# A change to a kernel

A Trainium2 kernel in Tile. Each change is traced through the code before it is run; then its result is given, and at the end why.

## The inputs

From the reference program:

~~~python
D_MODEL = 1024
BATCH = 1
SEQ = 256
DEPTH = 2
CHUNK = 64
HEAD_DIM = 64
N_HEADS_ATTN = 8
N_IDX_HEADS = 4
IDX_DIM = 64
TOPK_MAX = 256
Q_BLOCK = 64
N_HEADS_RET = 4
N_HEADS_MLSTM = 4
CONV_WIDTH = 4
ROPE_THETA = 10000.0
N_EXPERTS = 16
N_GROUPS = 4
EXPERTS_PER_GROUP = N_EXPERTS // N_GROUPS
TOP_K_EXPERTS = 2
D_FF_EXPERT = 256
LN_EPS = 1e-5
MIX_ATTN = N_HEADS_ATTN * HEAD_DIM
MIX_RET = N_HEADS_RET * HEAD_DIM
MIX_MLSTM = N_HEADS_MLSTM * HEAD_DIM
D_MIX = MIX_ATTN + MIX_RET + MIX_MLSTM
DEEPNORM_ALPHA = (2.0 * DEPTH) ** 0.25
DEEPNORM_BETA = (8.0 * DEPTH) ** -0.25
SPLIT_SIZES = (
    MIX_ATTN, MIX_ATTN, MIX_ATTN,
    N_IDX_HEADS * IDX_DIM, IDX_DIM, N_IDX_HEADS,
    MIX_RET, MIX_RET, MIX_RET, MIX_RET,
    MIX_MLSTM, MIX_MLSTM, MIX_MLSTM, MIX_MLSTM,
    N_HEADS_MLSTM, N_HEADS_MLSTM,
)
IN_PROJ_WIDTH = sum(SPLIT_SIZES)
SPLIT_OFFSETS = tuple(int(v) for v in np.cumsum((0,) + SPLIT_SIZES)[:-1])
SPLIT_POINTS = SPLIT_OFFSETS[1:]
BLOCK = 128
def setup_inputs(seed=0):
    out = dict(first_inputs(seed))
    for name, value in second_inputs(seed + 1).items():
        if name != "x":
            out[name + "_2"] = value
    return out
def setup_inputs(seed=0):
    import zlib
    import numpy as np
    out = dict(_drawn_inputs(seed))
    spreads = {}
    factors = {'i_bias': 64.0,
     'conv_b': 4.193,
     'lam_k1_2': 5.04,
     'lam_q2_2': 3.417,
     'lam_k2_2': 3.135,
     'gmlp_ln_b_2': 5.255,
     'swa_sinks_2': 4.212,
     'g_ple_gate_2': 4.403}
    for name, (base, spread) in spreads.items():
        noise = np.random.default_rng([zlib.crc32(name.encode()), seed]).standard_normal(out[name].shape)
        drawn = base * np.exp(spread * noise) if base else spread * noise
        out[name] = __import__('jax').numpy.asarray(drawn.astype(out[name].dtype))
    for name, factor in factors.items():
        out[name] = (out[name] * factor).astype(out[name].dtype)
    return out
~~~

## The kernel

This version passes the check below. Parts that the changes do not touch are left out, as marked.

~~~python
import math
from contextlib import ExitStack
import numpy as np
import concourse.bass as bass
import concourse.tile as tile
from concourse import mybir
F32 = mybir.dt.float32
F32R = mybir.dt.float32r
BF = mybir.dt.bfloat16
I32 = mybir.dt.int32
AF = mybir.ActivationFunctionType
OP = mybir.AluOpType
AX = mybir.AxisListType
PSUM = bass.MemoryType.PSUM
ET = mybir.EngineType
D = 1024
ALPHA = (2.0 * 2) ** 0.25
LN_EPS = 1e-5
RMS_EPS = 1e-6
BIG = 1e30
MAGIC = 12582912.0
def host_constants():
    half = 32
    inv = (10000.0 ** (-np.arange(half) / half)).astype(np.float32)
    lg = np.log1p(-(2.0 ** (-5.0 - np.arange(4))))
# ... lines 26 to 32 left out
    ident = np.eye(128)
    lower = np.where(q[:, None] > q[None, :], -BIG, 0.0)
    before = (q[:, None] < q[None, :]).astype(np.float64)
# ... lines 36 to 43 left out
    sl = np.concatenate([-slopes[6:] * math.sqrt(32.0), -slopes[:6] * 8.0]).astype(f)
# ... lines 45 to 53 left out
class Build:
    def __init__(self, tc, A, out, es, stop=None):
        self.tc, self.nc, self.A, self.out, self.es, self.stop = tc, tc.nc, A, out, es, stop
        self.cst = self.pool("cst")
        self.wp = self.pool("wp")
        self.b4p = self.pool("b4")
        self.sm = self.pool("sm", bufs=2)
        self.ps = self.pool("ps", space=PSUM)
        self.WF, self.WH = 4, 3
        self.NB4 = 13
    def pool(self, name, bufs=1, es=None, **k):
        return (es or self.es).enter_context(self.tc.tile_pool(name=name, bufs=bufs, **k))
    def b4(self, shape, dt=F32):
        return self.b4p.tile(shape, dt, name="b4", bufs=self.NB4)
    def mm(self, shape=(128, 512)):
        return self.ps.tile(list(shape), F32, name="mm", bufs=4)
    def tp(self, shape=(128, 4, 128)):
        return self.ps.tile(list(shape), F32, name="tp", bufs=2)
    def sc(self, shape=(128, 512)):
        return self.ps.tile(list(shape), F32, name="sc", bufs=2)
    def small(self, shape, dt=F32, name="s", bufs=2):
        return self.sm.tile(shape, dt, name=name, bufs=bufs)
    def piece(self, parts, n=2048, gain=None):
        nc = self.nc
        wf = self.wp.tile([128, 2048], F32, name="wf", bufs=self.WF)
        for view, src in parts:
            nc.sync.dma_start(view(wf), src)
        wh = self.wp.tile([128, 2048], F32R, name="wh", bufs=self.WH)
        wl = self.wp.tile([128, 2048], F32R, name="wl", bufs=self.WH)
        if gain is None:
            h = n // 2
            for s in (slice(0, h), slice(h, n)):
                nc.scalar.copy(wh[:, s], wf[:, s])
                nc.vector.tensor_tensor(wl[:, s], wf[:, s], wh[:, s], OP.subtract)
        else:
            h = n // 4
            for k in range(4):
                s = slice(k * h, (k + 1) * h)
                g = gain[:, k:k + 1]
                nc.scalar.activation(wh[:, s], wf[:, s], AF.Copy, scale=g)
                nc.vector.scalar_tensor_tensor(wl[:, s], wf[:, s], g, wh[:, s], op0=OP.mult, op1=OP.subtract)
        return wh, wl
    def cols(self, w, k0, ranges, gain=None):
        n = sum(i[1] for i in ranges)
        parts = []
        o = 0
        for c0, m in ranges:
            src = w[k0 * 128:(k0 + 4) * 128, c0:c0 + m].rearrange("(k p) n -> p k n", p=128)
# ... lines 102 to 106 left out
    def rows(self, w, r0):
        src = w[r0:r0 + 256].rearrange("(k p) n -> p k n", p=128)
        a, b = self.piece([(lambda wf: wf.rearrange("p (k n) -> p k n", k=2), src)])
        return a.rearrange("p (k n) -> p k n", k=2), b.rearrange("p (k n) -> p k n", k=2)
    def mm3(self, o, xh, xl, wh, wl, start, stop):
        m = self.nc.tensor.matmul
        m(o, xh, wh, start=start, stop=False)
        m(o, xh, wl, start=False, stop=False)
        m(o, xl, wh, start=False, stop=stop)
    def split(self, h, l, src):
        self.nc.scalar.copy(h, src)
        self.nc.vector.tensor_tensor(l, src, h, OP.subtract)
    def rsqrt(self, v, n, eps, scale=1.0, keep=None):
        nc = self.nc
        c = 64.0 / 9.0
        w = self.small([128, n], name="rs_v")
        nc.vector.tensor_scalar(w, v, scale * c, eps * c, op0=OP.mult, op1=OP.add)
        z = self.small([128, n], I32, name="rs_z")
        nc.vector.tensor_scalar(z, w.bitcast(I32), -0.5, float(0x5F3759DF), op0=OP.mult, op1=OP.add)
        y = z.bitcast(F32)
        h = self.small([128, n], name="rs_h")
        nc.vector.tensor_scalar(h, w, -4.5 / 64.0, None, op0=OP.mult)
        t = self.small([128, n], name="rs_t")
        y1 = self.small([128, n], name="rs_y1")
        r = self.small([128, n], name=keep or "rs_y", bufs=4)
        def yyw(y, w):
            if n == 1:
                nc.vector.scalar_tensor_tensor(t, y, y, w, op0=OP.mult, op1=OP.mult)
            else:
                nc.vector.tensor_tensor(t, y, y, OP.mult)
                nc.vector.tensor_tensor(t, t, w, OP.mult)
        yyw(y, w)
        nc.vector.scalar_tensor_tensor(t, t, -10.0 / 3.0, t, op0=OP.add, op1=OP.mult)
        nc.vector.scalar_tensor_tensor(y1, t, 5.0, y, op0=OP.add, op1=OP.mult)
        yyw(y1, h)
        nc.vector.scalar_tensor_tensor(r, t, 1.5, y1, op0=OP.add, op1=OP.mult)
        return r
    def bcast(self, vec):
        v = self.b4([128, D])
        self.nc.gpsimd.dma_start(v, vec[None, :].to_broadcast([128, D]))
        return v
# ... lines 148 to 156 stand in the diff
        nc.vector.tensor_copy(self.lower, sq[:, 128:256])
        self.before = c.tile([128, 128], BF, name="before")
        nc.vector.tensor_copy(self.before, sq[:, 256:384])
        self.onesb = c.tile([128, 128], BF, name="onesb")
        nc.vector.memset(self.onesb, 1.0)
        self.ones = c.tile([128, 128], F32, name="ones")
        nc.vector.memset(self.ones, 1.0)
        self.krow = c.tile([128, 160], F32, name="krow")
        nc.sync.dma_start(self.krow, A["k_row"])
        self.xs = [self.b4([128, D]) for _ in range(2)]
        rows = self.b4([20, D])
        r = 0
        self.vrow = {}
        for name in ("c", "ln_mix_g", "ln_mix_b", "ln_ffn_g", "ln_ffn_b", "g_pre_mix_2",
# ... lines 171 to 182 left out
        self.vt = c.tile([128, 8, 20], F32, name="vt")
# ... lines 184 to 194 left out
        for l in range(2):
            self.mt.append(c.tile([128, 12, 4], F32, name=f"mt{l}"))
# ... lines 197 to 199 left out
        nc, A, c = self.nc, self.A, self.cst
# ... lines 201 to 234 left out
    def ada(self, n):
        nc, A = self.nc, self.A
        for _ in range(n):
            if not self.ada_todo:
                return
            l, r, k0 = self.ada_todo.pop(0)
            cs = slice(2048 * r, 2048 * (r + 1))
            if k0 == 0:
                self.ada_row = self.cst.tile([128, 512], F32, name="adarow")
# ... lines 244 to 247 left out
            for k in (k0, k0 + 1):
                wf = self.wp.tile([128, 2048], F32, name="wf", bufs=self.WF)
# ... lines 250 to 260 left out
    def gain(self, l, which):
        nc = self.nc
        m = self.mt[l].rearrange("p c b -> p (c b)")
        o = 24 * which + 16
        g = self.b4([128, D])
        for q in range(2):
            p = self.sc()
            for j in range(4):
                k = 4 * q + j
                dg = self.small([128, 128], name="diag", bufs=2)
                nc.vector.tensor_scalar(dg, self.ident, m[:, o + k:o + k + 1], None, op0=OP.mult)
                nc.tensor.matmul(p[:, j * 128:(j + 1) * 128], self.ones, dg)
            nc.scalar.activation(g[:, 512 * q:512 * q + 512], p, AF.Identity, bias=1.0)
        return g
    def mod(self, l, which, gname, bname, gl):
# ... lines 276 to 279 left out
        G = self.cst.tile([128, 8], F32, name="G", bufs=2)
        B = self.cst.tile([128, 8], F32, name="B", bufs=2)
        if gname is None:
            nc.vector.tensor_scalar(G, scl, 1.0, None, op0=OP.add)
            nc.vector.tensor_copy(B, sh)
        else:
            gv = self.vt[:, :, self.vrow[gname] + gl]
            bv = self.vt[:, :, self.vrow[bname] + gl]
            nc.vector.scalar_tensor_tensor(G, scl, 1.0, gv, op0=OP.add, op1=OP.mult)
# ... lines 289 to 299 stand in the diff
                k = 4 * q + j
# ... lines 301 to 315 stand in the diff
        for t in range(2):
            hh, hl = hs[t][-2:]
            ps = self.mm()
            for k in range(8):
                wh, wl = pieces[k // 4]
                self.mm3(ps[:, :n], hh[:, k], hl[:, k], wh[:, k % 4], wl[:, k % 4], k == 0, k == 7)
            use(t, ps)
        self.ada(self.ada_rate)
    def rope(self, x, nh, t, o):
        nc = self.nc
        a = self.mp.tile([128, nh, 64], F32, name="ra")
        b = self.mp.tile([128, nh, 64], F32, name="rb")
        xv = x.rearrange("p (h s d) -> p h s d", s=2, d=32)
        cb = self.cos[:, t].rearrange("p (s d) -> p s d", s=2)[:, None].to_broadcast([128, nh, 2, 32])
        sb = self.sin[:, t].rearrange("p (s d) -> p s d", s=2)[:, None].to_broadcast([128, nh, 2, 32])
# ... lines 331 to 345 left out
    def mix1(self, l, hs):
        nc, A = self.nc, self.A
        w = A["w_in"][l]
        with ExitStack() as es:
            mp = self.mp = self.pool(f"mix1_{l}", es=es, reuse_waits="tile")
# ... lines 351 to 491 left out
        tps = self.tp([128, n, 2, 128])
# ... lines 493 to 526 left out
        sq = T([128, 2, 256], "y512", bufs=2)
# ... lines 528 to 551 left out
    def mlstm(self, l, qk, mv, so, g, T):
# ... lines 553 to 557 left out
        S = lambda name: self.small([128, 2, 4], name=name)
# ... lines 559 to 597 left out
        for h in range(4):
# ... lines 599 to 611 left out
            nc.tensor.matmul(np_[0][:, h], sd[:, 0:128], mv[:, 0, h])
            nc.tensor.matmul(np_[1][:, h], sd[:, 128:256], mv[:, 0, h], start=True, stop=False)
            nc.tensor.matmul(np_[1][:, h], sd[:, 256:384], mv[:, 1, h], start=False, stop=True)
        y = T([128, 2, 256], "y512", bufs=2)
        for t in range(2):
            den = self.small([128, 4], name="den")
            nc.scalar.activation(den, np_[t][:, :, 64], AF.Abs)
            nc.vector.tensor_tensor(den, den, em[:, t], OP.max)
            nc.vector.reciprocal(den, den)
            nc.vector.tensor_scalar(den, den, 0.5, None, op0=OP.mult)
            yv = y[:, t].rearrange("p (h d) -> p h d", h=4)
            nc.vector.tensor_tensor(yv, np_[t][:, :, 0:64], den[:, :, None].to_broadcast([128, 4, 64]), OP.mult)
# ... lines 624 to 647 stand in the diff
            G, B = self.mod(l, 0, None, None, 0)
# ... lines 649 to 681 stand in the diff
            sc = S([128, 2, 16], "m_sc")
            nc.scalar.activation(sc, lt, AF.Exp, scale=-1.0)
# ... lines 684 to 710 stand in the diff
            nc.tensor.matmul(rk[:, 0], self.before, ogb[:, 0])
            nc.tensor.matmul(rk[:, 1], self.onesb, ogb[:, 0], start=True, stop=False)
            nc.tensor.matmul(rk[:, 1], self.before, ogb[:, 1], start=False, stop=True)
# ... lines 714 to 720 stand in the diff
            for t in range(2):
# ... lines 722 to 733 stand in the diff
            for t in range(2):
                nc.vector.tensor_scalar(gt[:, t], gt[:, t], gsum[:, t:t + 1], None, op0=OP.mult)
            cnt = S([128, 4], "m_cnt")
            nc.vector.tensor_copy(cnt, rk[:, 2])
# ... lines 738 to 763 stand in the diff
                    nc.tensor.matmul(gsp[:, g], P[t].bitcast(F32)[:, g * 128:(g + 1) * 128],
                                     gt[:, t, 4 * g:4 * g + 4], start=t == 0, stop=t == 1)
            gsl = S([128, 4, 4], "m_gsl")
            nc.vector.tensor_copy(gsl, gsp)
            PT = T([128, 4, 256], "PT", F32R)
            for g in range(0, 4, 2):
                tps = self.tp([128, 2, 2, 128])
                for i in range(2):
# ... lines 772 to 787 stand in the diff
                sl = T([128, 256], "sl", bufs=2)
# ... lines 789 to 828 stand in the diff
                gp5 = self.sc([128, 4])
                for t in range(2):
# ... lines 831 to 870 stand in the diff
        kd = self.b4([128, D])
        nc.sync.dma_start(kd, A["k_dist"])
        self.dist = c.tile([128, 2, 2, 256], F32R, name="dist")
        nc.scalar.copy(self.dist.rearrange("p a t k -> p (a t k)"), kd)
        self.junk = c.tile([128, 512], BF, name="junk")
        self.gsub = c.tile([128, 2, 64], F32, name="gsub")
        nc.gpsimd.dma_start(self.gsub, A["g_diff_sub_2"][None].to_broadcast([128, 2, 64]))
        self.sink = c.tile([128, 2, 6], F32, name="sink")
        nc.gpsimd.dma_start(self.sink, A["swa_sinks_2"][None].to_broadcast([128, 2, 6]))
        lv = c.tile([128, 4, 64], F32, name="lv")
        for i, n in enumerate(("lam_q1_2", "lam_k1_2", "lam_q2_2", "lam_k2_2")):
            nc.gpsimd.dma_start(lv[:, i].rearrange("p (l d) -> p l d", l=2), A[n][None].to_broadcast([128, 2, 32]))
        pr = self.small([128, 2, 64], name="lampr")
        nc.vector.tensor_tensor(pr, lv[:, 0:4:2], lv[:, 1:4:2], OP.mult)
        ls = self.small([128, 4], name="lamsum")
        nc.vector.tensor_reduce(ls, pr.rearrange("p i (l d) -> p (i l) d", l=2), AX.X, OP.add)
# ... lines 887 to 899 stand in the diff
        hl = self.b4([128, 8, 128], F32R)
        for q in range(2):
            t = self.tp()
            for j in range(4):
                k = 4 * q + j
# ... lines 905 to 917 stand in the diff
        for c in range(2):
            nc.scalar.activation(self.junk, y[c], AF.Square, accum_out=ss[:, c:c + 1])
        o = self.b4([128, D])
        for c in range(2):
            s = slice(512 * c, 512 * c + 512)
            nc.vector.tensor_tensor(o[:, s], y[c], g[:, s], OP.mult)
        s1 = self.small([128, 1], name="ar_s1")
        nc.vector.tensor_tensor(s1, ss[:, 0:1], ss[:, 1:2], OP.add)
        r = self.rsqrt(s1, 1, RMS_EPS, scale=half * half / D)
        if half != 1.0:
            nc.vector.tensor_scalar(r, r, half, None, op0=OP.mult)
        for c in range(2):
            s = slice(512 * c, 512 * c + 512)
            nc.vector.scalar_tensor_tensor(o[:, s], o[:, s], r, x[:, s], op0=OP.mult, op1=OP.add)
        return self.enter(o) if enter else o
    def mix2(self, l, x):
        nc, A = self.nc, self.A
        w = A["w_in_2"][l]
        hs = x
        G = self.vt[:, :, self.vrow["g_pre_mix_2"] + l]
        rr = [i[1] for i in x]
        with ExitStack() as es:
            mp = self.mp = self.pool(f"mix2_{l}", es=es, reuse_waits="tile")
# ... lines 941 to 976 left out
            def diff_head(h):
                PT = T([128, 2, 256], "PT", bufs=2)
                tps = self.tp([128, 2, 2, 128])
                sc = 32.0 ** -0.5
                dg = slope(h)
                for t in range(2):
# ... lines 983 to 988 left out
                    P = T([128, 2, 256], "P", bufs=2)
# ... lines 990 to 1103 left out
        sq = self.b4([128, 2, 384])
        nc.scalar.activation(sq, ya, AF.Square)
        ss = self.small([128, 12], name="yass")
# ... lines 1107 to 1137 left out
        ps = [[self.mm() for _ in range(2)] for _ in range(2)]
        pieces = {}
# ... lines 1140 to 1155 left out
        nc, A = self.nc, self.A
        pt = self.b4([128, 2, 256])
        nc.gpsimd.dma_start(pt, A["p_2"][l, 0].rearrange("(t p) d -> p t d", p=128))
        ph = self.b4([128, 2, 2, 256], F32R)
        tps = self.tp([128, 2, 2, 128])
# ... lines 1161 to 1164 left out
        wh, wl = self.rows(A["w_ple_up_2"][l], 0)
# ... lines 1166 to 1175 left out
    def ffn(self, l, x):
        nc, A = self.nc, self.A
        hs = x
        G = self.vt[:, :, self.vrow["g_pre_ffn_2"] + l]
        w1, w2 = A["w_ffn_in_2"][l], A["w_ffn_out_2"][l]
        with ExitStack() as es:
            mp = self.pool(f"ffn_{l}", es=es, reuse_waits="tile")
# ... lines 1183 to 1185 left out
            def up(j):
                fh, fl = T([128, 2, 256], "fh", F32R, 2), T([128, 2, 256], "fl", F32R, 2)
                pieces = [self.cols(w1, 4 * i, [(256 * j, 256), (2816 + 256 * j, 256)], G) for i in range(2)]
                for t in range(2):
# ... lines 1190 to 1198 left out
                    tps = self.tp([128, 2, 128])
# ... lines 1200 to 1204 left out
            def down(j, fh, fl):
                wh, wl = self.rows(w2, 256 * j)
                for t in range(2):
                    s = slice(t * 128, (t + 1) * 128)
                    for kk in range(2):
                        for c in range(2):
                            cs = slice(512 * c, 512 * c + 512)
                            self.mm3(acc[t][c], fh[:, kk, s], fl[:, kk, s], wh[:, kk, cs], wl[:, kk, cs],
                                     j == 0 and kk == 0, j == 10 and kk == 1)
# ... lines 1214 to 1223 left out
    def ple(self, l, x, e):
        nc, A = self.nc, self.A
        hs = x
        G = self.vt[:, :, self.vrow["g_ple_gate_2"] + l]
# ... lines 1228 to 1233 left out
        for c in range(2):
            cs = slice(512 * c, 512 * c + 512)
# ... lines 1236 to 1241 left out
    def block2(self, l, x):
        A = self.A
        ps = self.mix2(l, x)
        g = self.bcast(A["g_post_mix_2"][l])
        x = [self.add_rms(ps[t], g, x[t][0]) for t in range(2)]
        x, e = self.ffn(l, x)
        return self.ple(l, x, e)
    def late_consts(self):
        nc, A, c = self.nc, self.A, self.cst
# ... lines 1251 to 1254 left out
        nc.gpsimd.dma_start(self.ib, A["i_bias"][None].to_broadcast([128, 2, 4]))
        nc.gpsimd.dma_start(self.fb, A["f_bias"][None].to_broadcast([128, 2, 4]))
        self.wr = c.tile([128, 8, 16], F32, name="wr")
        nc.gpsimd.dma_start(self.wr, A["w_router"].rearrange("(k p) n -> p k n", p=128))
        self.br = c.tile([128, 16], F32, name="br")
        nc.gpsimd.dma_start(self.br, A["b_router"][None].to_broadcast([128, 16]))
# ... lines 1261 to 1263 left out
        for h in range(4):
            nc.vector.tensor_scalar(self.negsel[:, h], self.ones[0:4], self.ident[0:4, h:h + 1], -1.0,
                                    op0=OP.mult, op1=OP.mult)
    def run(self):
        self.consts()
        self.rope_tables()
# ... lines 1270 to 1288 stand in the diff
        'ln_mix_g', 'ln_mix_b', 'w_router', 'b_router', 'w_gate', 'w_up', 'w_down', 'ln_ffn_g', 'ln_ffn_b',
        'p_2', 'g_pre_mix_2', 'w_in_2', 'lam_q1_2', 'lam_k1_2', 'lam_q2_2', 'lam_k2_2', 'g_diff_sub_2',
        'gmlp_ln_g_2', 'gmlp_ln_b_2', 'w_spatial_2', 'b_spatial_2', 'swa_sinks_2', 'w_out_2', 'g_post_mix_2',
        'g_pre_ffn_2', 'w_ffn_in_2', 'w_ffn_out_2', 'g_post_ffn_2', 'w_ple_up_2', 'w_ple_gate_2',
        'g_ple_gate_2', 'g_ple_post_2']
def kernel(**inputs):
# ... lines 1295 to 1297 left out
    arrays, A = {}, {}
    data = {n: np.ascontiguousarray(inputs[n]) for n in _INS}
    data.update(host_constants())
    for name, a in data.items():
        arrays[f"in_{name}_dram"] = a
        A[name] = nc.dram_tensor(f"in_{name}_dram", a.shape, mybir.dt.from_np(a.dtype), kind="ExternalInput").ap()
# ... lines 1304 to 1308 left out
~~~

## The check

Each version is built for the chip and then run in the instruction-level simulator with its race detector on. The run must end, and the outputs must be finite and agree with the reference within bounds. A version can fail by a data race, a semaphore race, a deadlock, NaN or inf, wrong values, a read of memory that it has not written, or a refusal by the build. The simulator fills memory that was never written with NaN and refuses most reads of bytes that still belong to an earlier tile. Tile gives a tile its slot at its first write; tiles of one tag take their slots in the order in which the code first writes them, while other ready work may be reordered; a deadlock over slots is found when the kernel is built.

## Change 1, to the kernel above

~~~diff
--- before.py
+++ after.py
@@ -148,9 +148,11 @@
     def consts(self):
         nc, A = self.nc, self.A
         c = self.cst
-        sq = c.tile([128, 384], F32, name="sq")
+        sq = self.b4([128, 384])
         nc.sync.dma_start(sq, A["k_sq"])
-        self.ident = sq[:, :128]
+        self.identr = c.tile([128, 128], F32R, name="identr")
+        self.ident = self.identr.bitcast(F32)
+        nc.vector.tensor_copy(self.identr, sq[:, :128])
         self.identb = c.tile([128, 128], BF, name="identb")
         nc.vector.tensor_copy(self.identb, sq[:, :128])
         self.lower = c.tile([128, 128], BF, name="lower")
@@ -289,11 +291,11 @@
             nc.vector.scalar_tensor_tensor(B, scl, 1.0, bv, op0=OP.add, op1=OP.mult)
             nc.vector.tensor_tensor(B, B, sh, OP.add)
         return G, B
-    def make_h(self, src, G, B, split=True):
+    def make_h(self, src, G, B):
         nc = self.nc
         h32 = self.b4([128, 8, 128])
-        hh = self.b4([128, 8, 128], F32R) if split else None
-        hl = self.b4([128, 8, 128], F32R) if split else None
+        hh = self.b4([128, 8, 128], F32R)
+        hl = self.b4([128, 8, 128], F32R)
         for q in range(2):
             t = self.tp()
             for j in range(4):
@@ -301,15 +303,11 @@
                 nc.tensor.transpose(t[:, j], src[:, k * 128:(k + 1) * 128], self.ident)
             for j in range(4):
                 k = 4 * q + j
-                if B is None:
-                    nc.vector.tensor_scalar(h32[:, k], t[:, j], G[:, k:k + 1], None, op0=OP.mult)
-                else:
-                    nc.vector.tensor_scalar(h32[:, k], t[:, j], G[:, k:k + 1], B[:, k:k + 1],
-                                            op0=OP.mult, op1=OP.add)
-            if split:
-                s = slice(4 * q, 4 * q + 4)
-                self.split(hh[:, s], hl[:, s], h32[:, s])
-        return h32, hh, hl
+                nc.scalar.activation(h32[:, k], t[:, j], AF.Identity, bias=B[:, k:k + 1], scale=G[:, k:k + 1])
+            s = slice(4 * q, 4 * q + 4)
+            nc.vector.tensor_copy(hh[:, s], h32[:, s])
+            nc.vector.tensor_tensor(hl[:, s], h32[:, s], hh[:, s], OP.subtract)
+        return hh, hl
     def proj(self, hs, w, ranges, use, gain=None):
         n = sum(i[1] for i in ranges)
         pieces = [self.cols(w, 0, ranges, gain), self.cols(w, 4, ranges, gain)]
@@ -624,24 +622,42 @@
         nc.vector.scalar_tensor_tensor(y, so, 1.0, y, op0=OP.add, op1=OP.mult)
         self.head_norm(y, T)
         return y
-    def resid_ln(self, t, ps, gB, x, g, b):
+    def affine(self, xn, g, b):
+        nc = self.nc
+        o = self.b4([128, D])
+        for c in range(2):
+            s = slice(512 * c, 512 * c + 512)
+            nc.vector.tensor_tensor(o[:, s], xn[:, s], g[:, s], OP.mult)
+            nc.vector.tensor_tensor(o[:, s], o[:, s], b[:, s], OP.add)
+        return o
+    def mean_var(self, halves):
+        nc = self.nc
+        st = self.small([128, 2, 6], name="bst")
+        for c in range(2):
+            nc.vector.bn_stats(st[:, c], halves[c])
+        mv = self.small([128, 2], name="bmv")
+        nc.vector.bn_aggr(mv, st)
+        return mv, self.rsqrt(mv[:, 1:2], 1, LN_EPS)
+    def resid_ln(self, ps, gB, x):
         nc = self.nc
         r = self.b4([128, D])
-        st = self.small([128, 2, 6], name="bst")
         for c in range(2):
             s = slice(512 * c, 512 * c + 512)
             nc.vector.tensor_tensor(r[:, s], ps[c], gB[:, s], OP.mult)
             nc.vector.scalar_tensor_tensor(r[:, s], x[:, s], ALPHA, r[:, s], op0=OP.mult, op1=OP.add)
-            nc.vector.bn_stats(st[:, c], r[:, s])
-        mv = self.small([128, 2], name="bmv")
-        nc.vector.bn_aggr(mv, st)
-        rs = self.rsqrt(mv[:, 1:2], 1, LN_EPS)
+        mv, rs = self.mean_var([r[:, :512], r[:, 512:]])
         xn = self.b4([128, D])
         nc.vector.tensor_scalar(xn, r, mv[:, 0:1], rs, op0=OP.subtract, op1=OP.mult)
-        x2 = self.b4([128, D])
-        nc.gpsimd.tensor_tensor(x2, xn, g, OP.mult)
-        nc.gpsimd.tensor_tensor(x2, x2, b, OP.add)
-        return xn, x2
+        return xn
+    def ln_psum(self, ps):
+        nc = self.nc
+        mv, rs = self.mean_var(ps)
+        xn = self.b4([128, D])
+        nb = self.small([128, 1], name="lnb")
+        nc.vector.scalar_tensor_tensor(nb, mv[:, 0:1], -1.0, rs, op0=OP.mult, op1=OP.mult)
+        nc.vector.tensor_scalar(xn[:, :512], ps[0], mv[:, 0:1], rs, op0=OP.subtract, op1=OP.mult)
+        nc.scalar.activation(xn[:, 512:], ps[1], AF.Identity, bias=nb, scale=rs)
+        return xn
     def block1(self, l, xn, x):
         A = self.A
         if l == 0:
@@ -649,33 +665,42 @@
         else:
             G, B = self.mod(l, 0, "ln_ffn_g", "ln_ffn_b", l - 1)
         hs = [self.make_h(xn[t], G, B) for t in range(2)]
-        self.ada_rate = 1 if l else 2
+        if l:
+            g, b = self.bcast(A["ln_ffn_g"][l - 1]), self.bcast(A["ln_ffn_b"][l - 1])
+            x = [self.affine(xn[t], g, b) for t in range(2)]
         ps = self.mix1(l, hs)
         gB = self.gain(l, 0)
-        g, b = self.bcast(A["ln_mix_g"][l]), self.bcast(A["ln_mix_b"][l])
-        r = [self.resid_ln(t, ps[t], gB, x[t], g, b) for t in range(2)]
-        xn, x = [i[0] for i in r], [i[1] for i in r]
-        if self.stop == f"mix{l}":
-            return x, x
         G, B = self.mod(l, 1, "ln_mix_g", "ln_mix_b", l)
-        return self.moe(l, xn, x, G, B)
-    def moe(self, l, xn, x, G, B):
+        xn = [self.resid_ln(ps[t], gB, x[t]) for t in range(2)]
+        out = self.moe(l, xn, G, B)
+        return [self.ln_psum(o) for o in out], None
+    def moe(self, l, xn, G, B):
         nc, A = self.nc, self.A
-        hs = [self.make_h(xn[t], G, B, split=False)[0] for t in range(2)]
-        xs = [(self.b4([128, D], F32R), self.b4([128, D], F32R)) for _ in range(2)]
-        for t in range(2):
-            self.split(xs[t][0], xs[t][1], xn[t])
         with ExitStack() as es:
             mp = self.pool(f"moe_{l}", es=es, reuse_waits="tile")
             T = lambda shape, name, dt=F32, bufs=1: mp.tile(shape, dt, name=name, bufs=bufs)
             S = lambda shape, name, dt=F32: self.small(shape, dt, name=name, bufs=1)
+            wr = S([128, 8, 16], "m_wr")
+            nc.vector.tensor_tensor(wr, self.wr, G[:, :, None].to_broadcast([128, 8, 16]), OP.mult)
+            rbp = self.sc([128, 256])
+            for k in range(8):
+                nc.tensor.matmul(rbp[0:16, 0:1], self.wr[:, k], B[:, k:k + 1], start=k == 0, stop=k == 7)
+            rb = S([16, 1], "m_rb")
+            nc.vector.tensor_copy(rb, rbp[0:16, 0:1])
+            xs = []
             lg = self.sc([128, 256])
             for t in range(2):
+                xT = self.b4([128, 8, 128])
+                for q in range(2):
+                    tps = self.tp()
+                    for j in range(4):
+                        k = 4 * q + j
+                        nc.tensor.transpose(tps[:, j], xn[t][:, k * 128:(k + 1) * 128], self.ident)
+                    nc.scalar.copy(xT[:, 4 * q:4 * q + 4], tps)
                 for k in range(8):
-                    nc.tensor.matmul(lg[0:16, t * 128:(t + 1) * 128], self.wr[:, k], hs[t][:, k],
-                                     start=k == 0, stop=k == 7)
+                    nc.tensor.matmul(lg[0:16, t * 128:(t + 1) * 128], wr[:, k], xT[:, k], start=k == 0, stop=k == 7)
             ls = T([16, 256], "xg", bufs=2)
-            nc.vector.tensor_copy(ls, lg[0:16])
+            nc.vector.tensor_scalar(ls, lg[0:16], rb, None, op0=OP.add)
             lt = self.sc([128, 2, 16])
             for t in range(2):
                 nc.tensor.transpose(lt[:, t], ls[:, t * 128:(t + 1) * 128], self.ident[0:16, 0:16])
@@ -684,27 +709,31 @@
             nc.vector.tensor_scalar(sc, sc, 1.0, None, op0=OP.add)
             nc.vector.reciprocal(sc, sc)
             bb = S([128, 8, 4], "m_b")
-            for t in range(2):
-                nc.vector.tensor_tensor(bb[:, 4 * t:4 * t + 4].rearrange("p g e -> p (g e)"), sc[:, t], self.br, OP.add)
+            nc.vector.tensor_tensor(bb.rearrange("p (t g) e -> p t (g e)", t=2), sc,
+                                    self.br[:, None].to_broadcast([128, 2, 16]), OP.add)
+            TT = nc.vector.tensor_tensor
+            mx, mn = S([128, 8, 2], "m_mx"), S([128, 8, 2], "m_mn")
+            TT(mx, bb[:, :, 0:2], bb[:, :, 2:4], OP.max)
+            TT(mn, bb[:, :, 0:2], bb[:, :, 2:4], OP.min)
+            m1, m2, gs = S([128, 8], "m_m1"), S([128, 8], "m_m2"), S([128, 2, 4], "m_gs")
+            lo = S([128, 8], "m_lo")
+            TT(m1, mx[:, :, 0], mx[:, :, 1], OP.max)
+            TT(lo, mx[:, :, 0], mx[:, :, 1], OP.min)
+            TT(m2, mn[:, :, 0], mn[:, :, 1], OP.max)
+            TT(m2, lo, m2, OP.max)
+            TT(gs.rearrange("p t g -> p (t g)"), m1, m2, OP.add)
             desc = self.krow[:, 128:132]
-            d84 = desc[:, None].to_broadcast([128, 8, 4])
-            def first_max(v, n, name):
-                m = S([128, n], name + "m")
-                nc.vector.tensor_reduce(m, v, AX.X, OP.max)
+            def first(v, m, n, name):
                 e = S([128, n, 4], name + "e")
-                nc.vector.tensor_tensor(e, v, m[:, :, None].to_broadcast([128, n, 4]), OP.is_equal)
-                nc.vector.tensor_tensor(e, e, desc[:, None].to_broadcast([128, n, 4]), OP.mult)
+                TT(e, v, m[:, :, None].to_broadcast([128, n, 4]), OP.is_equal)
+                TT(e, e, desc[:, None].to_broadcast([128, n, 4]), OP.mult)
                 r = S([128, n], name + "r")
                 nc.vector.tensor_reduce(r, e, AX.X, OP.max)
-                nc.vector.tensor_tensor(e, e, r[:, :, None].to_broadcast([128, n, 4]), OP.is_equal)
-                return e, m
-            s1, m1 = first_max(bb, 8, "f1")
-            b2 = S([128, 8, 4], "m_b2")
-            nc.vector.scalar_tensor_tensor(b2, s1, -3e38, bb, op0=OP.mult, op1=OP.add)
-            s2, m2 = first_max(b2, 8, "f2")
-            gs = S([128, 2, 4], "m_gs")
-            nc.vector.tensor_tensor(gs.rearrange("p t g -> p (t g)"), m1, m2, OP.add)
-            og, _ = first_max(gs, 2, "f3")
+                TT(e, e, r[:, :, None].to_broadcast([128, n, 4]), OP.is_equal)
+                return e
+            gm = S([128, 2], "m_gm")
+            nc.vector.tensor_reduce(gm, gs, AX.X, OP.max)
+            og = first(gs, gm, 2, "f3")
             ogb = S([128, 2, 4], "m_ogb", BF)
             nc.vector.tensor_copy(ogb, og)
             rk = self.sc([128, 3, 4])
@@ -714,7 +743,7 @@
             nc.tensor.matmul(rk[:, 2], self.onesb, ogb[:, 0], start=True, stop=False)
             nc.tensor.matmul(rk[:, 2], self.onesb, ogb[:, 1], start=False, stop=True)
             t1 = S([128, 2, 4], "m_t1")
-            nc.vector.tensor_tensor(t1, rk[:, 0:2], og, OP.mult)
+            TT(t1, rk[:, 0:2], og, OP.mult)
             rank = S([128, 2], "m_rank")
             nc.vector.tensor_reduce(rank, t1, AX.X, OP.add)
             P = [T([128, 512], f"P{t}", F32R) for t in range(2)]
@@ -722,12 +751,38 @@
                 for g in range(4):
                     nc.vector.tensor_scalar(P[t][:, g * 128:(g + 1) * 128], self.krow[:, :128], rank[:, t:t + 1],
                                             og[:, t, g:g + 1], op0=OP.is_equal, op1=OP.mult)
+            for t in range(2):
+                h, lw = self.b4([128, D], F32R), self.b4([128, D], F32R)
+                for c in range(2):
+                    cs = slice(512 * c, 512 * c + 512)
+                    self.split(h[:, cs], lw[:, cs], xn[t][:, cs])
+                xs.append((h, lw))
+            XH = T([128, 8, 512], "XH", F32R)
+            XL = T([128, 8, 512], "XL", F32R)
+            def gather(P, n, XH, XL, bank):
+                for k in range(8):
+                    ks = slice(k * 128, (k + 1) * 128)
+                    ps = bank()
+                    for t in range(2):
+                        if n < 512:
+                            nc.tensor.matmul(ps[:, :n], xn[t][:, ks], P[t], start=t == 0, stop=t == 1)
+                            continue
+                        nc.tensor.matmul(ps, xs[t][0][:, ks], P[t], start=t == 0, stop=False)
+                        nc.tensor.matmul(ps, xs[t][1][:, ks], P[t], start=False, stop=t == 1)
+                    h = T([128, 512], "xg", bufs=2)
+                    nc.scalar.activation(h[:, :n], ps[:, :n], AF.Identity, bias=B[:, k:k + 1], scale=G[:, k:k + 1])
+                    nc.vector.tensor_copy(XH[:, k, :n], h[:, :n])
+                    nc.vector.tensor_tensor(XL[:, k, :n], h[:, :n], XH[:, k, :n], OP.subtract)
+            gather(P, 512, XH, XL, self.mm)
+            s1 = first(bb, m1, 8, "f1")
+            b2 = S([128, 8, 4], "m_b2")
+            nc.vector.scalar_tensor_tensor(b2, s1, -3e38, bb, op0=OP.mult, op1=OP.add)
+            s2 = first(b2, m2, 8, "f2")
             sel = S([128, 8, 4], "m_sel")
-            nc.vector.tensor_tensor(sel, s1, s2, OP.add)
-            nc.vector.tensor_tensor(sel, sel, og.rearrange("p t g -> p (t g)")[:, :, None].to_broadcast([128, 8, 4]),
-                                    OP.mult)
+            TT(sel, s1, s2, OP.add)
+            TT(sel, sel, og.rearrange("p t g -> p (t g)")[:, :, None].to_broadcast([128, 8, 4]), OP.mult)
             gt = S([128, 2, 16], "m_gt")
-            nc.vector.tensor_tensor(gt, sel.rearrange("p (t g) e -> p t (g e)", t=2), sc, OP.mult)
+            TT(gt, sel.rearrange("p (t g) e -> p t (g e)", t=2), sc, OP.mult)
             gsum = S([128, 2], "m_gsum")
             nc.vector.tensor_reduce(gsum, gt, AX.X, OP.add)
             nc.vector.reciprocal(gsum, gsum)
@@ -738,26 +793,10 @@
             fl = S([128, 2], "m_fl")
             nc.vector.tensor_reduce(fl[:, 0:1], cnt, AX.X, OP.max)
             nc.vector.tensor_scalar(cnt, cnt, 128.0, 1.0 / 32.0, op0=OP.is_gt, op1=OP.mult)
-            nc.vector.tensor_tensor(cnt, cnt, self.krow[:, 132:136], OP.mult)
+            TT(cnt, cnt, self.krow[:, 132:136], OP.mult)
             nc.vector.tensor_reduce(fl[:, 1:2], cnt, AX.X, OP.add)
             fli = S([128, 2], "m_fli", I32)
             nc.vector.tensor_copy(fli, fl)
-            XH = T([128, 8, 512], "XH", F32R)
-            XL = T([128, 8, 512], "XL", F32R)
-            def gather(P, n, XH, XL):
-                for k in range(8):
-                    ks = slice(k * 128, (k + 1) * 128)
-                    ps = self.mm()
-                    for t in range(2):
-                        if n < 512:
-                            nc.tensor.matmul(ps[:, :n], xn[t][:, ks], P[t], start=t == 0, stop=t == 1)
-                            continue
-                        nc.tensor.matmul(ps, xs[t][0][:, ks], P[t], start=t == 0, stop=False)
-                        nc.tensor.matmul(ps, xs[t][1][:, ks], P[t], start=False, stop=t == 1)
-                    h = T([128, 512], "xg", bufs=2)
-                    nc.vector.tensor_scalar(h[:, :n], ps[:, :n], G[:, k:k + 1], B[:, k:k + 1], op0=OP.mult, op1=OP.add)
-                    self.split(XH[:, k, :n], XL[:, k, :n], h[:, :n])
-            gather(P, 512, XH, XL)
             gsp = self.sc([128, 4, 4])
             for g in range(4):
                 for t in range(2):
@@ -772,16 +811,30 @@
                     for t in range(2):
                         nc.tensor.transpose(tps[:, i, t], P[t].bitcast(F32)[:, (g + i) * 128:(g + i + 1) * 128], self.ident)
                 nc.scalar.copy(PT[:, g:g + 2], tps.rearrange("p i t c -> p i (t c)"))
-            def expert(wg, wu, wd, XH, XL, s0, gate, ps, first, last):
-                def load(k0):
-                    parts = []
-                    for i, w in enumerate((wg, wu)):
-                        parts.append((lambda wf, i=i: wf.rearrange("p (k n) -> p k n", k=4)[:, :, 256 * i:256 * i + 256],
-                                      w[k0 * 128:(k0 + 4) * 128].rearrange("(k p) n -> p k n", p=128)))
-                    a, b = self.piece(parts)
-                    return a.rearrange("p (k n) -> p k n", k=4), b.rearrange("p (k n) -> p k n", k=4)
-                pieces = [load(0), load(4)]
-                gu = self.sc()
+            gB = self.gain(l, 1)
+            if l == 0:
+                self.ada(4)
+            g_, b_ = self.bcast(A["ln_mix_g"][l]), self.bcast(A["ln_mix_b"][l])
+            out = [[self.mm() for _ in range(2)] for _ in range(2)]
+            for t in range(2):
+                x = self.affine(xn[t], g_, b_)
+                xh, xl = self.b4([128, D], F32R), self.b4([128, D], F32R)
+                for c in range(2):
+                    cs = slice(512 * c, 512 * c + 512)
+                    nc.scalar.activation(xh[:, cs], x[:, cs], AF.Copy, scale=ALPHA)
+                    nc.vector.scalar_tensor_tensor(xl[:, cs], x[:, cs], ALPHA, xh[:, cs], op0=OP.mult, op1=OP.subtract)
+                    nc.tensor.matmul(out[t][c], self.identr, xh[:, cs], start=True, stop=False)
+                    nc.tensor.matmul(out[t][c], self.identr, xl[:, cs], start=False, stop=False)
+            def load(wg, wu, k0):
+                parts = []
+                for i, w in enumerate((wg, wu)):
+                    parts.append((lambda wf, i=i: wf.rearrange("p (k n) -> p k n", k=4)[:, :, 256 * i:256 * i + 256],
+                                  w[k0 * 128:(k0 + 4) * 128].rearrange("(k p) n -> p k n", p=128)))
+                a, b = self.piece(parts)
+                return a.rearrange("p (k n) -> p k n", k=4), b.rearrange("p (k n) -> p k n", k=4)
+            def expert(wg, wu, wd, XH, XL, s0, gate, ps, first, last, pieces=None):
+                pieces = pieces or [load(wg, wu, 0), load(wg, wu, 4)]
+                gu = self.tp([128, 512])
                 for k in range(8):
                     wh, wl = pieces[k // 4]
                     self.mm3(gu, XH[:, k, s0:s0 + 128], XL[:, k, s0:s0 + 128], wh[:, k % 4], wl[:, k % 4], k == 0, k == 7)
@@ -789,40 +842,43 @@
                 nc.scalar.activation(sl, gu[:, :256], AF.Silu)
                 hid = T([128, 256], "hid", bufs=2)
                 nc.vector.scalar_tensor_tensor(hid, sl, gate, gu[:, 256:], op0=OP.mult, op1=OP.mult)
-                tps = self.tp([128, 2, 128])
-                for i in range(2):
-                    nc.tensor.transpose(tps[:, i], hid[:, i * 128:(i + 1) * 128], self.ident)
-                dh, dl = T([128, 2, 128], "dh", F32R, 2), T([128, 2, 128], "dl", F32R, 2)
-                self.split(dh, dl, tps)
-                wh, wl = self.rows(wd, 0)
-                for kk in range(2):
-                    for c in range(2):
-                        cs = slice(512 * c, 512 * c + 512)
-                        self.mm3(ps[c], dh[:, kk], dl[:, kk], wh[:, kk, cs], wl[:, kk, cs],
-                                 first and kk == 0, last and kk == 1)
-            ys = []
-            for g in range(4):
-                ps = [self.mm(), self.mm()]
-                for j in range(4):
-                    e = 4 * g + j
-                    expert(A["w_gate"][l, e], A["w_up"][l, e], A["w_down"][l, e], XH, XL, 128 * g,
-                           gsl[:, g, j:j + 1], ps, j == 0, j == 3)
+                def down():
+                    tps = self.tp([128, 2, 128])
+                    for i in range(2):
+                        nc.tensor.transpose(tps[:, i], hid[:, i * 128:(i + 1) * 128], self.ident)
+                    dh, dl = T([128, 2, 128], "dh", F32R, 2), T([128, 2, 128], "dl", F32R, 2)
+                    self.split(dh, dl, tps)
+                    wh, wl = self.rows(wd, 0)
+                    for kk in range(2):
+                        for c in range(2):
+                            cs = slice(512 * c, 512 * c + 512)
+                            self.mm3(ps[c], dh[:, kk], dl[:, kk], wh[:, kk, cs], wl[:, kk, cs],
+                                     first and kk == 0, last and kk == 1)
+                return down
+            def scatter(ps, lhs, last):
                 yh, yl = self.b4([128, D], F32R), self.b4([128, D], F32R)
                 for c in range(2):
                     cs = slice(512 * c, 512 * c + 512)
-                    self.split(yh[:, cs], yl[:, cs], ps[c])
-                ys.append((yh, yl))
-            gB = self.gain(l, 1)
+                    y = T([128, 512], "xg", bufs=2)
+                    nc.vector.tensor_tensor(y, ps[c], gB[:, cs], OP.mult)
+                    self.split(yh[:, cs], yl[:, cs], y)
+                    for t in range(2):
+                        nc.tensor.matmul(out[t][c], lhs(t), yh[:, cs], start=False, stop=False)
+                        nc.tensor.matmul(out[t][c], lhs(t), yl[:, cs], start=False, stop=last)
+            wx = lambda e: (A["w_gate"][l, e], A["w_up"][l, e], A["w_down"][l, e])
+            pieces = [load(*wx(0)[:2], k) for k in (0, 4)]
             engs = [ET.PE, ET.Activation, ET.DVE, ET.SP]
             nmax = nc.values_load(fli[0:1, 0:1], engines=engs, min_val=0, max_val=256)
             gover = nc.values_load(fli[0:1, 1:2], engines=[ET.SP], min_val=0, max_val=12)
             with self.tc.If(nmax > 128):
-                P5 = [T([128, 128], f"P{t}") for t in range(2)]
+                t5 = self.b4([128, 4, 128])
+                P5 = [t5[:, t] for t in range(2)]
                 o5 = S([128, 2], "m_o5")
                 nc.vector.tensor_scalar(o5, rank, 128.0, None, op0=OP.subtract)
                 for t in range(2):
                     nc.vector.tensor_scalar(P5[t], self.krow[:, :128], o5[:, t:t + 1], None, op0=OP.is_equal)
-                gather(P5, 128, XH, XL)
+                XH5, XL5 = self.b4([128, 8, 128], F32R), self.b4([128, 8, 128], F32R)
+                gather(P5, 128, XH5, XL5, self.sc)
                 gsum5 = S([128, 2, 4], "m_g5")
                 for t in range(2):
                     nc.vector.tensor_reduce(gsum5[:, t], gt[:, t].rearrange("p (g e) -> p e g", e=4), AX.X, OP.add)
@@ -831,40 +887,27 @@
                     nc.tensor.matmul(gp5, P5[t], gsum5[:, t], start=t == 0, stop=t == 1)
                 gs5 = S([128, 4], "m_gs5")
                 nc.vector.tensor_copy(gs5, gp5)
-                ps = [self.mm(), self.mm()]
-                for j in range(4):
-                    e = gover + j
-                    expert(A["w_gate"][l, e], A["w_up"][l, e], A["w_down"][l, e], XH, XL, 0,
-                           gs5[:, j:j + 1], ps, j == 0, j == 3)
                 tps = self.tp([128, 2, 128])
                 for t in range(2):
                     nc.tensor.transpose(tps[:, t], P5[t], self.ident)
-                PT5 = T([128, 2, 128], "sl", F32R, 2)
+                PT5 = self.b4([128, 2, 128], F32R)
                 nc.scalar.copy(PT5, tps)
-                for c in range(2):
-                    yh, yl = T([128, 512], "xg", F32R, 2), T([128, 512], "xg", F32R, 2)
-                    self.split(yh, yl, ps[c])
-                    for t in range(2):
-                        pt = self.sc()
-                        nc.tensor.matmul(pt, PT5[:, t], yh, start=True, stop=False)
-                        nc.tensor.matmul(pt, PT5[:, t], yl, start=False, stop=True)
-                        for i in range(2):
-                            cs = slice(512 * c + 256 * i, 512 * c + 256 * i + 256)
-                            y5 = T([128, 256], "hid", bufs=2)
-                            nc.vector.tensor_tensor(y5, pt[:, 256 * i:256 * i + 256], gB[:, cs], OP.mult)
-                            nc.vector.scalar_tensor_tensor(x[t][:, cs], y5, 1.0 / ALPHA, x[t][:, cs],
-                                                           op0=OP.mult, op1=OP.add)
-            out = [[self.mm() for _ in range(2)] for _ in range(2)]
-            for t in range(2):
-                for g in range(4):
-                    for c in range(2):
-                        cs = slice(512 * c, 512 * c + 512)
-                        lhs = PT[:, g, t * 128:(t + 1) * 128]
-                        nc.tensor.matmul(out[t][c], lhs, ys[g][0][:, cs], start=g == 0, stop=False)
-                        nc.tensor.matmul(out[t][c], lhs, ys[g][1][:, cs], start=False, stop=g == 3)
-            g_, b_ = self.bcast(A["ln_ffn_g"][l]), self.bcast(A["ln_ffn_b"][l])
-            r = [self.resid_ln(t, out[t], gB, x[t], g_, b_) for t in range(2)]
-            return [i[0] for i in r], [i[1] for i in r]
+                ps = [self.sc(), self.sc()]
+                for j in range(4):
+                    e = gover + j
+                    expert(*wx(e), XH5, XL5, 0, gs5[:, j:j + 1], ps, j == 0, j == 3)()
+                scatter(ps, lambda t: PT5[:, t], False)
+            todo = None
+            for e in range(16):
+                g, j = divmod(e, 4)
+                if j == 0:
+                    ps = [self.sc(), self.sc()]
+                down = expert(*wx(e), XH, XL, 128 * g, gsl[:, g, j:j + 1], ps, j == 0, j == 3, pieces)
+                pieces = None
+                down()
+                if j == 3:
+                    scatter(ps, lambda t, g=g: PT[:, g, t * 128:(t + 1) * 128], e == 15)
+            return out
     def consts2(self, es):
         nc, A = self.nc, self.A
         c = self.pool("b2c", es=es)
@@ -887,13 +930,20 @@
         nc.scalar.activation(ls, ls, AF.Exp)
         self.nlam = c.tile([128, 2], F32, name="nlam")
         nc.vector.tensor_tensor(self.nlam, ls[:, 2:4], ls[:, 0:2], OP.subtract)
-        self.lam_init = []
         for l in range(2):
             li = 0.8 - 0.6 * math.exp(-0.3 * l)
             nc.vector.tensor_scalar(self.nlam[:, l:l + 1], self.nlam[:, l:l + 1], li, None, op0=OP.subtract)
             nc.vector.tensor_scalar(self.gsub[:, l], self.gsub[:, l], 1.0 - li, None, op0=OP.mult)
         self.gsel = c.tile([4, 4, 64], F32, name="gsel")
         nc.vector.tensor_copy(self.gsel, self.ident[0:4, 0:4, None].to_broadcast([4, 4, 64]))
+    def inv_rms(self, x):
+        nc = self.nc
+        s2 = self.small([128, 2], name="en_s2")
+        for c in range(2):
+            nc.scalar.activation(self.junk, x[:, 512 * c:512 * c + 512], AF.Square, accum_out=s2[:, c:c + 1])
+        ss = self.small([128, 1], name="en_ss")
+        nc.vector.tensor_tensor(ss, s2[:, 0:1], s2[:, 1:2], OP.add)
+        return self.rsqrt(ss, 1, RMS_EPS, scale=1.0 / D, keep="en_r")
     def enter(self, x):
         nc = self.nc
         hh = self.b4([128, 8, 128], F32R)
@@ -905,13 +955,14 @@
                 nc.tensor.transpose(t[:, j], x[:, k * 128:(k + 1) * 128], self.ident)
             s = slice(4 * q, 4 * q + 4)
             self.split(hh[:, s], hl[:, s], t)
-        s2 = self.small([128, 2], name="en_s2")
-        for c in range(2):
-            nc.scalar.activation(self.junk, x[:, 512 * c:512 * c + 512], AF.Square, accum_out=s2[:, c:c + 1])
-        ss = self.small([128, 1], name="en_ss")
-        nc.vector.tensor_tensor(ss, s2[:, 0:1], s2[:, 1:2], OP.add)
-        r = self.rsqrt(ss, 1, RMS_EPS, scale=1.0 / D, keep="en_r")
-        return x, r, hh, hl
+        return x, self.inv_rms(x), hh, hl
+    def enter_first(self, xn):
+        A = self.A
+        g, b = [self.vt[:, :, self.vrow[n] + 1] for n in ("ln_ffn_g", "ln_ffn_b")]
+        hs = [self.make_h(xn[t], g, b) for t in range(2)]
+        gB, bB = self.bcast(A["ln_ffn_g"][1]), self.bcast(A["ln_ffn_b"][1])
+        x = [self.affine(xn[t], gB, bB) for t in range(2)]
+        return [(x[t], self.inv_rms(x[t]), *hs[t]) for t in range(2)]
     def add_rms(self, y, g, x, half=1.0, enter=True):
         nc = self.nc
         ss = self.small([128, 2], name="ar_ss")
@@ -1270,19 +1321,15 @@
         self.late_consts()
         self.ada_todo = [(l, r, k) for l in range(2) for r in range(3) for k in range(0, 8, 2)]
         self.ada(4)
+        self.ada_rate = 1
         xn = x = self.xs
         for l in range(2):
             xn, x = self.block1(l, xn, x)
-            if self.stop in (f"mix{l}", f"moe{l}"):
-                break
-        if self.stop is None or self.stop[0] == "b":
-            with ExitStack() as es:
-                self.consts2(es)
-                x = [self.enter(x[t]) for t in range(2)]
-                for l in range(2):
-                    x = self.block2(l, x)
-                    if self.stop and self.stop[-1] == str(l):
-                        break
+        with ExitStack() as es:
+            self.consts2(es)
+            x = self.enter_first(xn)
+            for l in range(2):
+                x = self.block2(l, x)
         for t in range(2):
             self.nc.sync.dma_start(self.out[t * 128:(t + 1) * 128], x[t])
 _INS = ['x', 'c', 'positions', 'w_ada', 'b_ada', 'w_in', 'i_bias', 'f_bias', 'conv_w', 'conv_b', 'w_out',
~~~

### Trace

**1. The diff, hunk by hunk.**
- `consts`: `sq` moves to tag `b4`; `identr` (F32R) is new and `ident` is its F32 view.
- `make_h`: always splits; ScalarE applies `G`, `B`; returns `hh, hl`.
- `affine`, `mean_var` and `ln_psum` are new; `resid_ln` returns only `xn`.
- `block1`: `x` for layer 1 is rebuilt before `mix1`; `ada_rate` is no longer set here.
- `moe` router: `G`, `B` are folded into `wr` and `rb`; the top two come from max/min.
- `gather` moves earlier and takes a `bank` function; the `xs` splits move into the pool scope.
- `out` (four `mm` tiles) opens before the experts; `gu` moves from `sc` to `tp`; `ps` from `mm` to `sc`.
- `pieces` for expert 0 are loaded before `tc.If`; the `If` body gets `b4` tiles and `scatter`.
- `inv_rms` and `enter_first` are new; `run` sets `ada_rate = 1`.

**2. `sq` in the rotating tag.** Its printed readers are `identr`, `identb`, `lower` and `before`, all copies inside `consts`. Later code reads `self.ident`, now backed by the pool `cst`. `tensor_copy(self.identr, ...)` writes those bytes before any transpose reads them. The values 0 and 1 survive any rounding to F32R.

**3. Router algebra.** The logit is the sum over features of `wr·(G·xT + B)`, which equals `(wr·G)·xT + wr·B`; `wr` and `rb` are these two factors. `rbp[0:16, 0:1]` is the only part written and the only part read. For four values a..d, the second largest is `max(min(mx), max(mn))`, which is `m2`. With values 4, 1, 3, 2: `mx` = (4, 2), `mn` = (3, 1), `lo` = 2, `m2` = 3, as required. `first(b2, m2, ...)` finds it, since `b2 = 0·(-3e38) + bb` is exact on unmasked entries.

**4. PSUM groups.** Each `out[t][c]` starts with `start=True` on `identr × xh`, adds `xl`, and stops at `e == 15`. Each is [128, 512] fp32, a full 2 KiB bank of its own, so no other `start` clears its bits. The sum is `ALPHA·x + gB·y`, as in the old `resid_ln`. The `mm` tag has four slots: `gather` cycles eight tiles through them and finishes before `out` takes all four. After that, printed code uses only `sc` and `tp`. In an expert, `gu` and `tps` take the two `tp` slots, and `gu` is last read by `hid`. `ps` holds both `sc` slots until `scatter` reads them. The banks are 4 + 2 + 2 = 8. In `ln_psum`, VectorE reads `ps[0]` and ScalarE reads `ps[1]`, after `bn_stats` through `rs`.

**5. The `ada` schedule.** `ada_todo` has 2·3·4 = 24 items. The old rate was 2 in layer 0 and 1 in layer 1; the new rate is 1, plus `ada(4)` in `moe`. Layer 0 needs 12 items by `gain(0, 1)`, so at least 8 `proj` calls must come from `mix1`. The number of `proj` calls and the writes of `mt` are in lines left out, so this cannot be counted.

**6. `wh`/`wl` slots across the `If`.** The lines are `self.WF, self.WH = 4, 3` and `wh = self.wp.tile(..., name="wh", bufs=self.WH)`. Does the prefetch leave enough slots for the conditional block?
- `pieces = [load(*wx(0)[:2], k) for k in (0, 4)]` writes tiles A0 and A1 of `wh`, and likewise of `wl`, before the `If`.
- Their last readers are the `mm3` calls of `expert(..., pieces)` at `e = 0`, after the `If`. An `If` block is scheduled as one unit that does not interleave with outside instructions, so A0 and A1 hold two of the three slots throughout.
- Inside, `expert` is called with `pieces=None`, so `[load(wg, wu, 0), load(wg, wu, 4)]` creates C0 and then C1, with one slot free.
- C0 takes the free slot. C1 needs C0 released. C0's last readers are the `mm3` calls for k = 0..3 (`pieces[k // 4]` = 0), which need `XH5`, `XL5` and `gu`, not C1.
- On ScalarE the copies into C1 come in the code before the matmuls, but those matmuls run on TensorE and wait on nothing behind C1's copies. C0 is released, C1 takes the slot, and k = 4..7 run.
- `self.rows(wd, 0)` creates C2, which waits for C1's readers k = 4..7; `tps`, `dh` and `dl` precede it in the code. The next expert's C3 waits for C2's `down` matmuls.

A slot comes from the free pool at the first write, so one slot carries the chain serially and no cycle forms here. This rests on free-pool allocation: under strict rotation C1 would wait on A0, which is last read after the block.

**7. `b4` slots, 13.** Entering `moe` in layer 0, the live tiles are `xn` (2); `x`, `r` and the first `gB` are dead after `resid_ln`.
- `xT` (2) is transient. The `xs` splits add 4, dead after the first `gather`, because the `n < 512` branch reads `xn`.
- Before the `If`: `xn` 2, `gB` 1, `g_`/`b_` 2, and `x`, `xh`, `xl` for two tokens blocks 6, making 11; with `xs` already releasable this fits.
- Inside the `If`: `xn` 2, `gB` 1, `t5`, `XH5`, `XL5`, `PT5`, `yh`, `yl`, making 9.
- In `block1` for layer 1: `xn` 2, `h32` 2, `hs` 4, `g`/`b` 2, `x` 2, making 12. Through `mix1`, `hs` and `x` hold 6, no more than layer 0 holds with `hs` and `xs`.
- `enter_first`: `kd` is released after its copy, and the same 12 remain.

Each count stays at or under 13.

**8. `sc` inside the `If`.** `gather` cycles eight `sc` tiles, `gp5` is read into `gs5`, and then `ps` takes both slots. The tiles `p` of `gain` are finished before. In `ada`, lines 244 to 247 and 250 to 260 are left out, so its PSUM tag is unseen; the call stands before `out` is first written.

**9. Unwritten bytes.** `t5[:, 2:4]` is never read. `XH5`/`XL5` are written in full over k = 0..7 at `n = 128`. `h[:, :n]` is read only where written. In `scatter`, `lhs(t)` and `yh` are both F32R; `P5` and `xn` are both F32. The new VectorE instructions take at most one PSUM tensor each, as the Trainium skill, page "PSUM — Partial Sum Buffer", requires.

**10. The accumulation across the `If`.** The `out` groups open outside the block, receive `start=False` matmuls inside it, and close outside. If the branch is skipped, the sum lacks only the overflow term, which is then zero, since `P5` would match no rank. The old `gather(P5, ...)` overwrote `XH`; the new one writes separate tiles, so the main experts that now follow read intact data. Whether the builder accepts a group spanning a block is not shown by the printed lines.

**11. Stage two entry.** `make_h(xn, g, b)` gives the transposed `g·xn + b`, the same as `enter` on the affine `x`. The tuple order `(x, r, hh, hl)` is kept. `ln_ffn_g` is in the `vrow` list, and `+ 1` selects layer 1. The removed GpSimd instructions take only their own dependencies along, and Tile generates those for the VectorE replacements. Pool `cst` shrinks by 1 KiB per partition.

**12. Forecast.** No printed line yields a certain fault. The riskiest new access is the write of C1 in tag `wh` inside the `If` while A0 and A1 are held; `pieces[k // 4]` closes it, because C0's readers do not need C1. A slot deadlock at build is the leading alternative, followed by an unwritten `mt` read from the lower `ada_rate` and a refusal of the spanning group. The version is expected to pass.

Verdict before the run: it passes the check (chance of passing: 57 in 100).

### Result

The version deadlocked.

~~~text
DeadlockException: Deadlock detected!
Tile adarow_4721 (needed by I-4722, InstMemset from kernel.py::246) is waiting for a slot of tag 'adarow' (without tag= or offset=, a tile's tag is its name) of pool 'cst' (bufs=1); all of that tag's slots are held by adarow_4203.
Tile wh_2418 (needed by I-2336, BassTileConditionalBlock from kernel.py::873) is waiting for a slot of tag 'wh' (without tag= or offset=, a tile's tag is its name) of pool 'wp' (bufs=3); only 2 of that tag's slots are held (by wh_2298, wh_2307), but this control-flow block can't start until as many are free as its body uses.
If the tiles on a line above must be live at the same time, raise bufs= for their tag or give some of them another tag.
  line 1352, in kernel: with tile.TileContext(nc) as tc, ExitStack() as es:
~~~

## Trying a fix

The last tile line of the message gives it: the conditional block needs `wh_2418`, tag `wh` has `bufs=3`, and `wh_2298` and `wh_2307` hold two. These match the two tiles of `pieces = [load(*wx(0)[:2], k) for k in (0, 4)]`, a line the change put before the `If`. Their last readers are the `mm3` calls at `e = 0`, after it. One slot is free. The body opens three tiles per `expert`, and the block must find its whole need free before it starts, so step 6's serial reuse of one slot cannot apply. Block and prefetch wait on each other. The `adarow` line is likely a consequence, in layer 1 work behind the block. A repair must hold no `wh` or `wl` across the block.

~~~diff
--- before.py
+++ after.py
@@ -867,5 +867,4 @@
                         nc.tensor.matmul(out[t][c], lhs(t), yl[:, cs], start=False, stop=last)
             wx = lambda e: (A["w_gate"][l, e], A["w_up"][l, e], A["w_down"][l, e])
-            pieces = [load(*wx(0)[:2], k) for k in (0, 4)]
             engs = [ET.PE, ET.Activation, ET.DVE, ET.SP]
             nmax = nc.values_load(fli[0:1, 0:1], engines=engs, min_val=0, max_val=256)
@@ -898,5 +897,5 @@
                     expert(*wx(e), XH5, XL5, 0, gs5[:, j:j + 1], ps, j == 0, j == 3)()
                 scatter(ps, lambda t: PT5[:, t], False)
-            todo = None
+            pieces = [load(*wx(0)[:2], k) for k in (0, 4)]
             for e in range(16):
                 g, j = divmod(e, 4)
~~~

With the load after the block, every earlier `wh` and `wl` tile has its readers before the block, so all three slots can come free. Tag `b4` holds `xn` (2) and `gB` across the start and the body opens six more, 9 of 13; `sc`, `tp` and `xg` hold nothing across it. No space is added. What remains is what the deadlock may have hidden: the `out` groups spanning the block, and the `ada` count, which rests on left-out lines. Chance of passing: 77 in 100.

The patched version passed the check.

The pass confirms that without expert 0's load before the `If` the build completes and the values agree; it was not run on a chip. The patch cures the fault and gives up only that prefetch. "must hold no `wh` or `wl` across the block" goes further than the message, which shows only that one free slot is too few and also offers a larger `bufs=`; the body's exact need is unprinted, and one held slot was untried. The `adarow` reading rests partly on left-out lines.

## Why change 1 failed

The rule comes from the message: a control-flow block "can't start until as many are free as its body uses", tag by tag. A tile written before the `If` whose last reader has to run after it cannot be released to meet that. Before the change each `expert` call loaded its own pieces, and no `wh` tile was held across the `If`.

On a chip. The build stops while the instructions are being ordered, so no program exists and nothing reaches a chip.

The trace in hindsight. Step 6 reached the right tag and counted correctly: two of three `wh` slots held, one free. It went wrong at "one slot carries the chain serially and no cycle forms here". It assumed that an `If` block can start with one free slot and reuse it serially, as in straight-line code. The step itself noted that the block "is scheduled as one unit", yet applied no entry condition.

Step 12 repeated the error with "`pieces[k // 4]` closes it". Step 7's `b4` count for the block holds: six body tiles against ten slots free at its entry. Steps 5 and 10 raised the `ada_rate` and the spanning `out` group; the patched version keeps both and passes.

To carry over. When a change writes tiles before a Tile control-flow block that are still read after it and not used inside it, count for each tag the slots left free at the block's entry and compare them with the tiles the body opens of that tag. Serial reuse of one free slot inside the body does not settle it.
